# A change to a kernel

A Trainium2 kernel in Tile for eight cores. Each change is traced through the code before it is run; then its result is given, and at the end why.

## The inputs

From the reference program:

~~~python
D_MODEL = 1024
BATCH = 1
SEQ = 512
DEPTH = 1
MEM_LEN = 256
CONV_CH = 512
CONV_GROUPS = 8
CONV_WIDTH = 3
MOBA_HEADS = 8
MOBA_HEAD_DIM = 64
MOBA_WIDTH = MOBA_HEADS * MOBA_HEAD_DIM
MOBA_BLOCK = 256
MOBA_TOPK = 3
MOBA_QCHUNK = 16
MEM_HEADS = 4
MEM_HEAD_DIM = 128
MEM_WIDTH = MEM_HEADS * MEM_HEAD_DIM
N_BRANCH = 3
IN_SPLITS = [CONV_CH, CONV_CH, CONV_CH, MOBA_WIDTH, MOBA_WIDTH, MOBA_WIDTH, MEM_WIDTH,
             D_MODEL, D_MODEL, D_MODEL]
IN_COLS = sum(IN_SPLITS)
D_FF = 2816
FFN_CONV_WIDTH = 3
EPS = 1e-6
kernel_name = "hybrid_gated_conv_moba_memxattn_block"
_drawn_inputs = setup_float32
def setup_float32(seed: int = 0) -> dict:
    key = jax.random.key(0)
    ks = jax.random.split(key, 24)
    nrm = lambda k, shape, scale: jax.random.normal(k, shape, jnp.float32) * scale
    D = D_MODEL
    return {
        "x": nrm(ks[0], (BATCH, SEQ, D), 1.0),
        "mem": nrm(ks[1], (BATCH, MEM_LEN, D), 1.0),
        "g_mix": 1.0 + nrm(ks[2], (D,), 0.02),
        "w_in": nrm(ks[3], (D, IN_COLS), D ** -0.5),
        "b_gate": nrm(ks[4], (N_BRANCH * D,), 0.02),
        "conv_w": nrm(ks[5], (CONV_WIDTH, CONV_CH), CONV_WIDTH ** -0.5),
        "conv_b": nrm(ks[6], (CONV_CH,), 0.02),
        "moba_q_gain": 1.0 + nrm(ks[7], (MOBA_HEAD_DIM,), 0.02),
        "moba_k_gain": 1.0 + nrm(ks[8], (MOBA_HEAD_DIM,), 0.02),
        "g_mem": 1.0 + nrm(ks[9], (D,), 0.02),
        "w_mem_kv": nrm(ks[10], (D, 2 * MEM_WIDTH), D ** -0.5),
        "memq_gain": 1.0 + nrm(ks[11], (MEM_HEAD_DIM,), 0.02),
        "memk_gain": 1.0 + nrm(ks[12], (MEM_HEAD_DIM,), 0.02),
        "w_br_conv": nrm(ks[13], (CONV_CH, D), CONV_CH ** -0.5),
        "w_br_moba": nrm(ks[14], (MOBA_WIDTH, D), MOBA_WIDTH ** -0.5),
        "w_br_mem": nrm(ks[15], (MEM_WIDTH, D), MEM_WIDTH ** -0.5),
        "w_o": nrm(ks[16], (D, D), D ** -0.5),
        "g_ffn": 1.0 + nrm(ks[17], (D,), 0.02),
        "w_up": nrm(ks[18], (D, 2 * D_FF), D ** -0.5),
        "ffn_conv_w": nrm(ks[19], (FFN_CONV_WIDTH, D_FF), FFN_CONV_WIDTH ** -0.5),
        "ffn_conv_b": nrm(ks[20], (D_FF,), 0.02),
        "w_down": nrm(ks[21], (D_FF, D), D_FF ** -0.5),
    }
def setup_float32(seed=0):
    import zlib
    import numpy as np
    out = dict(_drawn_inputs(seed))
    spreads = {}
    factors = {'g_mix': 2.931,
     'b_gate': 8.0,
     'conv_b': 21.052,
     'moba_q_gain': 25.127,
     'moba_k_gain': 30.624,
     'g_mem': 8.0,
     'memq_gain': 8.0,
     'memk_gain': 8.0,
     'g_ffn': 14.063,
     'ffn_conv_b': 19.57}
    for name, (base, spread) in spreads.items():
        noise = np.random.default_rng([zlib.crc32(name.encode()), seed]).standard_normal(out[name].shape)
        drawn = base * np.exp(spread * noise) if base else spread * noise
        out[name] = __import__('jax').numpy.asarray(drawn.astype(out[name].dtype))
    for name, factor in factors.items():
        out[name] = (out[name] * factor).astype(out[name].dtype)
    return out
def setup_inputs():
    return {k: jnp.asarray(v).astype(jnp.bfloat16) for k, v in setup_float32(0).items()}
~~~

## The kernel

This version passes the check below.

~~~python
from concourse import mybir
import concourse.bass as bass
from concourse.masks import make_identity
BF = mybir.dt.bfloat16
F32 = mybir.dt.float32
ALU = mybir.AluOpType
ACT = mybir.ActivationFunctionType
AX = mybir.AxisListType
EPS = 1e-6
ALL = ("core_a", "core_b", "hbm")
PAIR = ("core_a", "core_b")
def input_shard_spec():
    return {
        "conv_w": (None, ALL),
        "conv_b": (ALL,),
        "w_br_conv": (None, ALL),
        "w_br_moba": (None, ALL),
        "w_br_mem": (None, ALL),
        "w_o": (None, "hbm"),
        "ffn_conv_w": (None, ALL),
        "ffn_conv_b": (ALL,),
        "w_down": (None, "hbm"),
    }
def kernel(tc, ins, outs):
    nc = tc.nc
    V, A, P, T, S = nc.vector, nc.scalar, nc.gpsimd, nc.tensor, nc.sync
    NF = (128, 128, 96)
    with tc.sbuf_pool(name="sb", bufs=1) as sb, tc.psum_pool(name="ps", bufs=8) as pp:
        pid = nc.partition_id()
        pj = pid % 2
        pt = pid // 2
        def ps(shape, dt=F32, tag="A"):
            return pp.tile(shape, dt, name="ps" + tag, tag=tag, bufs={"A": 4, "B": 2, "C": 2}[tag])
        def st(shape, dt, name, tag=None):
            return sb.tile(shape, dt, name=name, tag=tag or name)
        E = mybir.EngineType
        window = []
        def ld(out, in_, size, cap=1100):
            ins_ = S.dma_start(out, in_).ins
            tot = size
            for n_, sz in reversed(window):
                tot += sz
                if tot > cap:
                    tc.add_manual_dep(ins_, n_.name, mybir.DependencyInfo(mybir.DependencyClass.Sync,
                                      mybir.DependencyReason.DATA), reason="load pacing")
                    break
            window.append((ins_, size))
        def ldk(tile, c0, src, n, kc, rate):
            for k in range(0, 8, kc):
                ld(tile[:, k:k + kc, c0:c0 + n], src[:, k:k + kc, :], kc * n * 256 * rate // 1024)
        epst = st([128, 1], F32, "epst")
        V.memset(epst[:], EPS)
        zz = st([128, 512], BF, "zz")
        V.memset(zz[:], 0.0)
        nhalf = st([128, 4], F32, "nhalf")
        V.memset(nhalf[:], -0.5)
        prow0 = st([18, 128], BF, "prow0")
        V.memset(prow0[:], 0.0)
        prow = st([16, 128], BF, "prow")
        V.memset(prow[:], 0.0)
        lnw = st([128, 1], F32, "lnw")
        A.activation(lnw[:], epst[:], ACT.Exp)
        A.dma_start(prow0[0:8, :], ins["g_mix"][:].rearrange("(k p) -> k p", p=128))
        x_sb = st([128, 4, 1024], BF, "x_sb")
        for i in range(4):
            ld(x_sb[:, i, :], ins["x"][0, 128 * i:128 * i + 128, :], 256, 1100)
        A.dma_start(prow0[8:16, :], ins["g_mem"][:].rearrange("(k p) -> k p", p=128))
        A.dma_start(prow0[16:17, 0:64], ins["moba_q_gain"][:][None, :])
        A.dma_start(prow0[17:18, 0:64], ins["moba_k_gain"][:][None, :])
        w_in = ins["w_in"]
        def win(c0, n):
            return w_in[:, bass.ds(c0, n)].rearrange("(k p) c -> p k c", p=128)
        wqkv = st([128, 8, 192], BF, "wqkv")
        for j in range(3):
            ld(wqkv[:, :, 64 * j:64 * j + 64], win(pid * 64 + (1536 + 512 * j), 64), 256)
        mem_sb = st([128, 2, 1024], BF, "mem_sb")
        for i in range(2):
            ld(mem_sb[:, i, :], ins["mem"][0, 128 * i:128 * i + 128, :], 256)
        S.dma_start(prow[0:1, :], ins["memq_gain"][:][None, :])
        S.dma_start(prow[1:2, :], ins["memk_gain"][:][None, :])
        wm = st([128, 8, 256], BF, "wm")
        for j in range(2):
            ldk(wm, 128 * j, ins["w_mem_kv"][:, bass.ds(pt * 128 + 512 * j, 128)].rearrange("(k p) c -> p k c", p=128), 128, 4, 2)
            if j == 0:
                S.dma_start(prow[2:5, 0:64], ins["conv_w"][:, :])
                S.dma_start(prow[5:6, 0:64], ins["conv_b"][:][None, :])
            else:
                S.dma_start(prow[6:9, :], ins["b_gate"][:].rearrange("(g c) -> g c", g=3)[:, bass.ds(pid * 128, 128)])
                S.dma_start(prow[9:13, :], ins["g_ffn"][:].rearrange("(j k p) -> k j p", p=128, j=2)[:, bass.ds(pj, 1), :])
        wqm = st([128, 8, 128], BF, "wqm")
        ldk(wqm, 0, win(pt * 128 + 3072, 128), 128, 4, 2)
        wcv = st([128, 8, 192], BF, "wcv")
        for s_, j in enumerate((1, 2, 0)):
            ld(wcv[:, :, 64 * s_:64 * s_ + 64], win(pid * 64 + 512 * j, 64), 256)
        wbm = st([128, 4, 128], BF, "wbm")
        wbc = st([128, 4, 128], BF, "wbc")
        wbe = st([128, 4, 128], BF, "wbe")
        wg = st([128, 8, 384], BF, "wg")
        ldk(wg, 128, win(pid * 128 + (3584 + 1024), 128), 128, 4, 2)
        for q in range(4):
            ld(wbm[:, q, :], ins["w_br_moba"][:, :].rearrange("(r q p) c -> q r p c", q=4, p=16)[q], 64)
        ldk(wg, 0, win(pid * 128 + 3584, 128), 128, 4, 2)
        for q in range(4):
            ld(wbc[:, q, :], ins["w_br_conv"][:, :].rearrange("(r q p) c -> q r p c", q=4, p=16)[q], 64)
        ldk(wg, 256, win(pid * 128 + (3584 + 2048), 128), 128, 4, 2)
        ld(wbe[:], ins["w_br_mem"][:, :].rearrange("(k p) c -> p k c", p=128), 256)
        x_my = st([128, 512], BF, "x_my")
        ld(x_my[:], ins["x"][0, bass.ds(pt * 128, 128), bass.ds(pj * 512, 512)], 128)
        prf = st([4, 352], BF, "prf")
        S.dma_start(prf[0:3, :], ins["ffn_conv_w"][:, :])
        S.dma_start(prf[3:4, :], ins["ffn_conv_b"][:][None, :])
        wo = st([128, 8, 512], BF, "wo")
        ldk(wo, 0, ins["w_o"][:, :].rearrange("(k p) c -> p k c", p=128), 512, 2, 1)
        wu = st([128, 8, 704], BF, "wu")
        for j in range(2):
            ldk(wu, 352 * j, ins["w_up"][:, bass.ds(pid * 352 + 2816 * j, 352)].rearrange("(k p) c -> p k c", p=128), 352, 2, 1)
        wd = []
        wdv = ins["w_down"][:, :].rearrange("(r q) c -> q r c", q=352)
        for i in range(3):
            w = st([NF[i], 8, 512], BF, f"wd{i}")
            ldk(w, 0, wdv[128 * i:128 * i + NF[i]], 512, 2, 1)
            wd.append(w)
        idb = st([128, 128], BF, "idb")
        make_identity(nc, idb[:])
        maskb = st([128, 128], BF, "maskb")
        P.memset(maskb[:], 0.0)
        P.affine_select(out=maskb[:], in_=maskb[:], compare_op=ALU.is_ge, fill=-1e30, base=0,
                        pattern=[[-1, 128]], channel_multiplier=1)
        ones = st([128, 1], BF, "ones")
        idf = st([128, 128], F32, "idf")
        id2 = st([128, 128], BF, "id2")
        xT = st([128, 8, 512], BF, "xT")
        ycv = st([64, 512], BF, "ycv")
        ymm = st([128, 256], BF, "ymm")
        ymo = st([64, 512], BF, "ymo")
        ycv_all = st([128, 4, 512], BF, "ycv_all")
        ymm_all = st([128, 8, 256], BF, "ymm_all")
        ymo_all = st([128, 4, 512], BF, "ymo_all")
        mg = st([128, 4, 2, 128], BF, "mg")
        mg_all = st([128, 8, 128], BF, "mg_all")
        x2t = st([128, 4, 128], BF, "x2t")
        x2g = st([128, 4, 128], BF, "x2g")
        xa = [st([128, 8, 256], BF, f"xa{h}") for h in range(2)]
        ssp = st([128, 1], F32, "ssp")
        ss_all = st([128, 8, 1], F32, "ss_all")
        hd = [st([NF[i], 4, 2, 128], BF, f"hd{i}") for i in range(3)]
        hd_all = [st([NF[i], 8, 128], BF, f"hd_all{i}") for i in range(3)]
        ob = [st([128, 256], BF, f"ob{h}") for h in range(2)]
        ob_all = [st([128, 8, 256], BF, f"ob_all{h}") for h in range(2)]
        recv = [ycv_all, ymm_all, ymo_all, mg_all, *xa, ss_all, *hd_all, *ob_all]
        with tc.collective(replica_groups=[list(range(8))], shared_outs=[r[:] for r in recv], sems=len(recv)) as cc, \
                tc.manual_schedule(engines={E.SP}):
            def send(idx, out_ap, in_ap, **kw):
                inc = cc.remote_dma_broadcast_einops(out_ap, in_ap, remote_sem=cc.sems[idx], **kw)
                cc.wait_inc(cc.sems[idx], inc, acquire=[recv[idx][:]])
            def send64(idx, out, y):
                inc = 0
                for q in range(4):
                    inc += cc.remote_dma_broadcast_einops(out[:, q, :], y[16 * q:16 * q + 16, :], remote_sem=cc.sems[idx],
                                                          repeat="R p t -> S (R p) t")
                cc.wait_inc(cc.sems[idx], inc, acquire=[out[:]])
            def rsq(o, i, scale, n):
                V.tensor_scalar(o, i, scale, EPS, op0=ALU.mult, op1=ALU.add)
                P.tensor_tensor(o, o, nhalf[:, 0:n], op=ALU.pow)
            def keepwarm(n, m=512):
                w_ = ps([128, 512], tag="C")
                for _ in range(n):
                    T.matmul(w_[:, 0:m], lhsT=zz[:, 0:128], rhs=zz[:, 0:m], start=True, stop=True)
            keepwarm(7)
            junk = st([128, 512], BF, "junk")
            junk2 = st([128, 512], BF, "junk2")
            ssa = st([128, 4], F32, "ssa")
            ssb = st([128, 4], F32, "ssb")
            rstd = st([128, 4], F32, "rstd")
            dg = [st([128, 128], BF, f"dg{i}") for i in range(4)]
            pv0 = st([128, 18], F32, "pv0")
            gqk = st([128, 1], F32, "gqk")
            def stat(src, i, a_, b_, r_):
                A.activation(junk[:], src[:, i, 0:512], ACT.Square, scale=1.0 / 32, accum_out=a_[:, i:i + 1])
                V.scalar_tensor_tensor(junk2[:], src[:, i, 512:1024], 1.0 / 1024, src[:, i, 512:1024],
                                       op0=ALU.mult, op1=ALU.mult, accum_out=b_[:, i:i + 1])
                V.scalar_tensor_tensor(r_[:, i:i + 1], a_[:, i:i + 1], EPS, b_[:, i:i + 1], op0=ALU.add, op1=ALU.add)
            def xstat(i):
                stat(x_sb, i, ssa, ssb, rstd)
                P.tensor_tensor(rstd[:, i:i + 1], rstd[:, i:i + 1], nhalf[:, 0:1], op=ALU.pow)
            def xdg(i):
                V.tensor_scalar(dg[i][:], idb[:], rstd[:, i:i + 1], None, op0=ALU.mult)
            def xtr(h):
                r = []
                for kk in range(4):
                    pt_ = ps([128, 2, 256], tag="A" if h == 0 else ("B" if kk < 2 else "C"))
                    r.append(pt_)
                    for k2 in range(2):
                        for ii in range(2):
                            T.matmul(pt_[:, k2, 128 * ii:128 * ii + 128],
                                     lhsT=x_sb[:, 2 * h + ii, 256 * kk + 128 * k2:256 * kk + 128 * k2 + 128],
                                     rhs=dg[2 * h + ii][:], start=True, stop=True)
                return r
            def xev(h, r, kk):
                for k2 in range(2):
                    k = 2 * kk + k2
                    o_ = xT[:, k, 256 * h:256 * h + 256]
                    if k2 == 0:
                        V.tensor_scalar(o_, r[kk][:, k2, :], pv0[:, k:k + 1], None, op0=ALU.mult)
                    else:
                        A.activation(o_, r[kk][:, k2, :], ACT.Copy, scale=pv0[:, k:k + 1])
            xstat(0)
            xstat(1)
            xdg(0)
            pst0 = ps([128, 18], BF, "B")
            T.transpose(pst0[:], prow0[:], idb[0:18, 0:18])
            V.tensor_copy(pv0[:], pst0[:])
            xstat(2)
            xdg(1)
            r0 = xtr(0)
            xstat(3)
            xdg(2)
            xev(0, r0, 0)
            xev(0, r0, 1)
            xdg(3)
            r1 = xtr(1)
            xev(0, r0, 2)
            xev(0, r0, 3)
            V.tensor_copy(idf[:], idb[:])
            for kk in range(4):
                xev(1, r1, kk)
            V.tensor_tensor(gqk[:], pv0[:, 16:17], pv0[:, 17:18], op=ALU.mult)
            def moba():
                qk = st([128, 4, 128], F32, "qk")
                vsb = st([128, 4, 64], BF, "vsb")
                sqq = st([128, 4, 128], F32, "sqq")
                ssq = st([128, 8], F32, "ssq")
                rq = st([128, 8], F32, "rq")
                qT = st([64, 512], F32, "qT")
                kT = st([64, 512], F32, "kT")
                pqs = []
                def qkv(h):
                    pq = ps([128, 2, 192])
                    pqs.append(pq)
                    for ii in range(2):
                        i = 2 * h + ii
                        for k in range(8):
                            T.matmul(pq[:, ii, :], lhsT=xT[:, k, 128 * i:128 + 128 * i], rhs=wqkv[:, k, :],
                                     start=(k == 0), stop=(k == 7))
                    hs = slice(2 * h, 2 * h + 2)
                    h4 = slice(4 * h, 4 * h + 4)
                    A.activation(sqq[:, hs, :], pq[:, :, 0:128], ACT.Square)
                    V.tensor_reduce(ssq[:, h4].rearrange("p (i s) -> p i s", s=2),
                                    sqq[:, hs, :].rearrange("p i (s d) -> p i s d", s=2), axis=AX.X, op=ALU.add)
                    rsq(rq[:, h4], ssq[:, h4], 1.0 / 64, 4)
                pqT = ps([64, 512])
                pkT = ps([64, 512])
                def tr(h):
                    hs = slice(2 * h, 2 * h + 2)
                    h4 = slice(4 * h, 4 * h + 4)
                    pq = pqs[h]
                    V.tensor_tensor(qk[:, hs, :].rearrange("p i (s d) -> p i s d", s=2),
                                    pq[:, :, 0:128].rearrange("p i (s d) -> p i s d", s=2),
                                    rq[:, h4].rearrange("p (i s) -> p i s", s=2).unsqueeze(3).to_broadcast([128, 2, 2, 64]),
                                    op=ALU.mult)
                    A.copy(vsb[:, hs, :], pq[:, :, 128:192])
                    for i in (2 * h, 2 * h + 1):
                        T.transpose(pkT[:, 128 * i:128 * i + 128], qk[:, i, 64:128], idf[:])
                    for i in (2 * h, 2 * h + 1):
                        T.transpose(pqT[:, 128 * i:128 * i + 128], qk[:, i, 0:64], idf[:])
                    A.copy(kT[:, 256 * h:256 * h + 256], pkT[:, 256 * h:256 * h + 256])
                    V.tensor_scalar(qT[:, 256 * h:256 * h + 256], pqT[:, 256 * h:256 * h + 256], gqk[0:64, :], None, op0=ALU.mult)
                pr_ = st([128, 4, 512], BF, "probs")
                mx = st([128, 4], F32, "mx")
                sm = st([128, 4], F32, "sm")
                dd = [st([128, 128], BF, f"dd{i}") for i in range(4)]
                sc = {}
                def score(i):
                    n = 128 * (i + 1)
                    s_ = sc[i] = ps([128, 512])
                    T.matmul(s_[:, 0:n], lhsT=qT[:, 128 * i:128 * i + 128], rhs=kT[:, 0:n], start=True, stop=False)
                    T.matmul(s_[:, n - 128:n], lhsT=idb[:], rhs=maskb[:], start=False, stop=True)
                def smax(i):
                    n = 128 * (i + 1)
                    V.tensor_reduce(mx[:, i:i + 1], sc[i][:, 0:n], axis=AX.X, op=ALU.max)
                    V.tensor_scalar(mx[:, i:i + 1], mx[:, i:i + 1], -0.125, None, op0=ALU.mult)
                    A.activation(pr_[:, i, 0:n], sc[i][:, 0:n], ACT.Exp, bias=mx[:, i:i + 1], scale=0.125,
                                 accum_out=sm[:, i:i + 1])
                def diag(i):
                    V.reciprocal(sm[:, i:i + 1], sm[:, i:i + 1])
                    V.tensor_scalar(dd[i][:], idb[:], sm[:, i:i + 1], None, op0=ALU.mult)
                pTs = st([128, 4, 512], BF, "pTs")
                tt = {}
                def ptr(i):
                    t_ = tt[i] = ps([128, 512])
                    for j in range(i + 1):
                        T.matmul(t_[:, 128 * j:128 * j + 128], lhsT=pr_[:, i, 128 * j:128 * j + 128], rhs=dd[i][:],
                                 start=True, stop=True)
                def pev(i):
                    n = 128 * (i + 1)
                    m_ = 128 * ((i + 1) // 2)
                    if m_:
                        A.copy(pTs[:, i, 0:m_], tt[i][:, 0:m_])
                    V.tensor_copy(pTs[:, i, m_:n], tt[i][:, m_:n])
                def pvm(py, o, i):
                    for j in range(i + 1):
                        T.matmul(py[:, o:o + 128], lhsT=vsb[:, j, :], rhs=pTs[:, i, 128 * j:128 * j + 128],
                                 start=(j == 0), stop=(j == i))
                qkv(0)
                yield
                qkv(1)
                yield
                tr(0)
                yield
                tr(1)
                yield
                score(0)
                score(1)
                smax(0)
                smax(1)
                yield
                score(2)
                score(3)
                smax(2)
                diag(0)
                diag(1)
                yield
                ptr(0)
                ptr(1)
                smax(3)
                pev(0)
                pev(1)
                yield
                diag(2)
                ptr(2)
                pev(2)
                yield
                py = ps([64, 512])
                for i in range(3):
                    pvm(py, 128 * i, i)
                diag(3)
                ptr(3)
                pev(3)
                V.tensor_copy(ymo[:, 0:384], py[:, 0:384])
                pvm(py, 384, 3)
                V.tensor_copy(ymo[:, 384:512], py[:, 384:512])
                send64(2, ymo_all, ymo)
                yield
            pv = st([128, 16], F32, "pv")
            gmm = st([128, 1], F32, "gmm")
            g2 = st([128, 4], F32, "g2")
            hb = st([128, 3], F32, "hb")
            dcv = [st([64, 64], BF, f"dcv{j}") for j in range(3)]
            def params():
                pst = ps([128, 16], BF, "C")
                T.transpose(pst[:], prow[:], idb[0:16, 0:16])
                V.tensor_copy(pv[:], pst[:])
                V.tensor_tensor(gmm[:], pv[:, 0:1], pv[:, 1:2], op=ALU.mult)
                V.tensor_scalar(g2[:], pv[:, 9:13], 0.5, None, op0=ALU.mult)
                V.tensor_scalar(hb[:], pv[:, 6:9], 0.5, None, op0=ALU.mult)
                for j in range(3):
                    V.tensor_scalar(dcv[j][:], idb[0:64, 0:64], pv[0:64, 2 + j:3 + j], None, op0=ALU.mult)
                V.tensor_scalar(id2[:], idb[:], 2.0, None, op0=ALU.mult)
                V.memset(ones[:], 1.0)
                yield
            def memattn():
                sma = st([128, 2], F32, "sma")
                smb = st([128, 2], F32, "smb")
                rstm = st([128, 2], F32, "rstm")
                dm = [st([128, 128], BF, f"dm{i}") for i in range(2)]
                for i in range(2):
                    stat(mem_sb, i, sma, smb, rstm)
                P.tensor_tensor(rstm[:], rstm[:], nhalf[:, 0:2], op=ALU.pow)
                yield
                for i in range(2):
                    V.tensor_scalar(dm[i][:], idb[:], rstm[:, i:i + 1], None, op0=ALU.mult)
                mT = st([128, 8, 256], BF, "mT")
                for kk in range(4):
                    t_ = ps([128, 2, 256], tag="B")
                    for k2 in range(2):
                        k = 2 * kk + k2
                        for i in range(2):
                            T.matmul(t_[:, k2, 128 * i:128 * i + 128], lhsT=mem_sb[:, i, 128 * k:128 * k + 128], rhs=dm[i][:],
                                     start=True, stop=True)
                        if k2 == 0:
                            V.tensor_scalar(mT[:, k, :], t_[:, k2, :], pv0[:, 8 + k:9 + k], None, op0=ALU.mult)
                        else:
                            A.activation(mT[:, k, :], t_[:, k2, :], ACT.Copy, scale=pv0[:, 8 + k:9 + k])
                    if kk % 2 == 1:
                        yield
                pkv = ps([128, 2, 256], tag="B")
                for i in range(2):
                    for k in range(8):
                        T.matmul(pkv[:, i, :], lhsT=mT[:, k, 128 * i:128 * i + 128], rhs=wm[:, k, :], start=(k == 0), stop=(k == 7))
                sqm = st([128, 4, 128], F32, "sqm")
                sskq = st([128, 4], F32, "sskq")
                rkq = st([128, 4], F32, "rkq")
                vm = st([128, 2, 128], BF, "vm")
                kq = st([128, 4, 128], F32, "kq")
                def norm(s_, p_):
                    hs = slice(2 * s_, 2 * s_ + 2)
                    A.activation(sqm[:, hs, :], p_[:, :, 0:128], ACT.Square)
                    V.tensor_reduce(sskq[:, hs], sqm[:, hs, :], axis=AX.X, op=ALU.add)
                    rsq(rkq[:, hs], sskq[:, hs], 1.0 / 128, 2)
                def app(s_, p_):
                    hs = slice(2 * s_, 2 * s_ + 2)
                    V.tensor_tensor(kq[:, hs, :], p_[:, :, 0:128], rkq[:, hs].unsqueeze(2).to_broadcast([128, 2, 128]), op=ALU.mult)
                norm(0, pkv)
                yield
                pqm = ps([128, 2, 128], tag="B")
                for i in range(2):
                    for k in range(8):
                        T.matmul(pqm[:, i, :], lhsT=xT[:, k, bass.ds(pj * 256 + 128 * i, 128)], rhs=wqm[:, k, :],
                                 start=(k == 0), stop=(k == 7))
                norm(1, pqm)
                yield
                pkq = ps([128, 2, 256], tag="C")
                kqT = st([128, 2, 256], F32, "kqT")
                app(0, pkv)
                A.copy(vm[:], pkv[:, :, 128:256])
                for i in range(2):
                    T.transpose(pkq[:, 0, 128 * i:128 * i + 128], kq[:, i, :], idf[:])
                A.copy(kqT[:, 0, :], pkq[:, 0, :])
                yield
                app(1, pqm)
                for i in range(2, 4):
                    T.transpose(pkq[:, 1, 128 * (i - 2):128 * (i - 2) + 128], kq[:, i, :], idf[:])
                V.tensor_scalar(kqT[:, 1, :], pkq[:, 1, :], gmm[:], None, op0=ALU.mult)
                yield
                psm = ps([128, 2, 256], tag="B")
                for i in range(2):
                    T.matmul(psm[:, i, :], lhsT=kqT[:, 1, 128 * i:128 * i + 128], rhs=kqT[:, 0, :], start=True, stop=True)
                mxm = st([128, 2], F32, "mxm")
                smm = st([128, 2], F32, "smm")
                pm = st([128, 2, 256], BF, "pm")
                isq = float(128 ** -0.5)
                V.tensor_reduce(mxm[:], psm[:], axis=AX.X, op=ALU.max)
                V.tensor_scalar(mxm[:], mxm[:], -isq, None, op0=ALU.mult)
                for i in range(2):
                    A.activation(pm[:, i, :], psm[:, i, :], ACT.Exp, bias=mxm[:, i:i + 1], scale=isq, accum_out=smm[:, i:i + 1])
                yield
                V.reciprocal(smm[:], smm[:])
                dn = [st([128, 128], BF, f"dn{i}") for i in range(2)]
                for i in range(2):
                    V.tensor_scalar(dn[i][:], idb[:], smm[:, i:i + 1], None, op0=ALU.mult)
                ptm = ps([128, 2, 256], tag="B")
                for j in range(2):
                    for i in range(2):
                        T.matmul(ptm[:, j, 128 * i:128 * i + 128], lhsT=pm[:, i, 128 * j:128 * j + 128], rhs=dn[i][:],
                                 start=True, stop=True)
                yield
                pmT = st([128, 2, 256], BF, "pmT")
                V.tensor_copy(pmT[:, 0, :], ptm[:, 0, :])
                A.copy(pmT[:, 1, :], ptm[:, 1, :])
                pym = ps([128, 256], tag="B")
                for j in range(2):
                    T.matmul(pym[:], lhsT=vm[:, j, :], rhs=pmT[:, j, :], start=(j == 0), stop=(j == 1))
                V.tensor_copy(ymm[:], pym[:])
                send(1, ymm_all[:], ymm[:], repeat="R p t -> S p R t")
                yield
            def conv():
                cs = st([64, 512], F32, "cs")
                bs = st([64, 512], F32, "bs")
                u = st([64, 514], BF, "u")
                V.memset(u[:, 0:2], 0.0)
                pc = ps([128, 512], tag="C")
                for k in range(8):
                    T.matmul(pc[:], lhsT=wcv[:, k, 0:128], rhs=xT[:, k, :], start=(k == 0), stop=(k == 7))
                A.copy(cs[:], pc[0:64, :])
                V.tensor_tensor(u[:, 2:514], cs[:], pc[64:128, :], op=ALU.mult)
                yield
                pb_ = ps([64, 512], tag="C")
                for k in range(8):
                    T.matmul(pb_[:], lhsT=wcv[:, k, 128:192], rhs=xT[:, k, :], start=(k == 0), stop=(k == 7))
                A.copy(bs[:], pb_[:])
                py = ps([64, 512], tag="A")
                for j in range(3):
                    T.matmul(py[:], lhsT=dcv[j][:], rhs=u[:, j:j + 512], start=(j == 0), stop=(j == 2))
                V.scalar_tensor_tensor(ycv[:], py[:], pv[0:64, 5:6], bs[:], op0=ALU.add, op1=ALU.mult)
                send64(0, ycv_all, ycv)
                yield
            th = {}
            def gates():
                for g in (1, 0, 2):
                    pg = ps([128, 512], tag="C")
                    for k in range(8):
                        T.matmul(pg[:], lhsT=wg[:, k, 128 * g:128 * g + 128], rhs=xT[:, k, :], start=(k == 0), stop=(k == 7))
                    z = st([128, 512], F32, f"z{g}")
                    A.activation(z[:], pg[:], ACT.Tanh, bias=hb[:, g:g + 1], scale=0.5)
                    th[g] = z
                    yield
            acc = st([128, 512], F32, "acc")
            tmp = st([128, 512], F32, "tmp")
            tmp2 = st([128, 512], F32, "tmp2")
            def branch(g, wt, rhs, o):
                pb_ = ps([128, 512])
                for k in range(4):
                    T.matmul(pb_[:], lhsT=wt[:, k, :], rhs=rhs(k), start=(k == 0), stop=(k == 3))
                V.scalar_tensor_tensor(o[:], th[g][:], 1.0, pb_[:], op0=ALU.add, op1=ALU.mult)
            gens = {"m": moba(), "e": memattn(), "c": conv(), "g": gates(), "p": params()}
            for ch in "m m e m m e m e p m e m e m e m e c e c e e e g g g".replace(" ", ""):
                next(gens[ch], None)
            for it in "mecgp":
                for _ in gens[it]:
                    pass
            branch(1, wbm, lambda k: ymo_all[:, k, :], acc)
            branch(0, wbc, lambda k: ycv_all[:, k, :], tmp)
            V.tensor_tensor(acc[:], acc[:], tmp[:], op=ALU.add)
            branch(2, wbe, lambda k: ymm_all[:, 2 * k:2 * k + 2, :], tmp2)
            v4 = lambda ap: ap.rearrange("p (t f) -> p t f", t=4)
            V.tensor_tensor(mg[:, :, 0, :], v4(acc[:]), v4(tmp2[:]), op=ALU.add)
            A.copy(mg[:, :, 1, :], mg[:, :, 0, :])
            send(3, mg_all[:], mg[:].rearrange("p t j f -> p (t j) f"), rearrange="R p S f -> S p R f")
            A.activation(lnw[:], lnw[:], ACT.Silu)
            pf = ps([128, 3, 4], BF, "C")
            for i in range(3):
                T.transpose(pf[0:NF[i], i, :], prf[:, 128 * i:128 * i + NF[i]], idb[0:4, 0:4])
            fv = st([128, 3, 4], F32, "fv")
            V.tensor_copy(fv[:, 0:2, :], pf[:, 0:2, :])
            V.tensor_copy(fv[0:96, 2, :], pf[0:96, 2, :])
            dfc = st([128, 3, 3, 128], BF, "dfc")
            for i in range(3):
                n = NF[i]
                for j in range(3):
                    V.tensor_scalar(dfc[0:n, i, j, 0:n], idb[0:n, 0:n], fv[0:n, i, j:j + 1], None, op0=ALU.mult)
            pxs = [ps([128, 2, 128]) for _ in range(2)]
            sq2 = st([128, 4, 128], BF, "sq2")
            for h in range(2):
                for i2 in range(2):
                    i = 2 * h + i2
                    T.matmul(pxs[h][:, i2, :], lhsT=x_my[:, 128 * i:128 * i + 128], rhs=id2[:], start=(i2 == 0), stop=False)
            for h in range(2):
                px = pxs[h]
                hs = slice(2 * h, 2 * h + 2)
                for i2 in range(2):
                    i = 2 * h + i2
                    for r in range(8):
                        T.matmul(px[:, i2, :], lhsT=wo[:, r, 128 * i:128 * i + 128], rhs=mg_all[:, r, :], start=False, stop=(i2 == 1 and r == 7))
                A.activation(x2g[:, 2 * h, :], px[:, 0, :], ACT.Copy, scale=g2[:, 2 * h:2 * h + 1])
                V.tensor_scalar(x2g[:, 2 * h + 1, :], px[:, 1, :], g2[:, 2 * h + 1:2 * h + 2], None, op0=ALU.mult)
                send(4 + h, xa[h][:], x2g[:, hs, :].rearrange("p i t -> p (i t)"), repeat="R p f -> S p R f")
                A.activation(sq2[:, hs, :], px[:], ACT.Square, scale=0.5)
                V.tensor_scalar(x2t[:, hs, :], px[:], 0.5, None, op0=ALU.mult)
            pss = ps([128, 1], tag="B")
            for i in range(4):
                T.matmul(pss[:], lhsT=sq2[:, i, :], rhs=ones[:, 0:1], start=(i == 0), stop=(i == 3))
            V.tensor_copy(ssp[:], pss[:])
            send(6, ss_all[:], ssp[:], repeat="R p f -> S p R f")
            pxm = ps([128, 512], tag="C")
            for i in range(4):
                T.matmul(pxm[:, 128 * i:128 * i + 128], lhsT=x2t[:, i, :], rhs=idb[:], start=True, stop=True)
            x2m = st([128, 512], F32, "x2m", tag="z0")
            A.copy(x2m[:], pxm[:])
            def xk(h, jj, i2):
                return xa[h][:].rearrange("p (t j) f -> p t j f", j=2)[:, :, jj, 128 * i2:128 * i2 + 128]
            def up(p_, c0, n, h):
                for jj in range(2):
                    for i2 in range(2):
                        k = 4 * jj + 2 * h + i2
                        T.matmul(p_[:], lhsT=wu[:, k, c0:c0 + n], rhs=xk(h, jj, i2),
                                 start=(h == 0 and jj == 0 and i2 == 0), stop=(h == 1 and jj == 1 and i2 == 1))
            pa = [ps([NF[i], 512]) for i in range(3)]
            for i in range(3):
                up(pa[i], 128 * i, NF[i], 0)
            up(pa[0], 0, NF[0], 1)
            rc = st([128, 4], F32, "rc")
            V.tensor_reduce(rc[:], ss_all[:, :, 0].rearrange("p (t j) -> p t j", j=2), axis=AX.X, op=ALU.add)
            rsq(rc[:], rc[:], 1.0 / 1024, 4)
            rcm = st([128, 1], F32, "rcm")
            V.tensor_copy(rcm[:], rc[:, bass.ds(pt, 1)])
            prb = ps([128, 512])
            for i in range(4):
                T.matmul(prb[:, 128 * i:128 * i + 128], lhsT=rc[:, i:i + 1].to_broadcast([128, 128]), rhs=idf[:],
                         start=True, stop=True)
            rb2 = st([128, 512], F32, "rb2", tag="z1")
            A.copy(rb2[:], prb[:])
            a_ = [st([NF[i], 514], BF, f"a{i}") for i in range(3)]
            s_ = [st([NF[i], 512], BF, f"s{i}") for i in range(3)]
            for i in range(3):
                if i:
                    up(pa[i], 128 * i, NF[i], 1)
                V.memset(a_[i][:, 0:2], 0.0)
                V.tensor_tensor(a_[i][:, 2:514], pa[i][:], rb2[0:NF[i], :], op=ALU.mult)
            pbs = []
            def taps(i):
                n = NF[i]
                pt_ = ps([n, 512], tag="C")
                for j in range(3):
                    T.matmul(pt_[:], lhsT=dfc[0:n, i, j, 0:n], rhs=a_[i][:, j:j + 512], start=(j == 0), stop=(j == 2))
                A.activation(s_[i][:], pt_[:], ACT.Silu, bias=fv[0:n, i, 3:4])
            def bproj(i):
                n = NF[i]
                pb_ = ps([n, 512], tag="AB"[i % 2])
                pbs.append(pb_)
                for h in range(2):
                    up(pb_, 352 + 128 * i, n, h)
            def hid(i):
                V.tensor_tensor(hd[i][:, :, 0, :], v4(s_[i][:]), v4(pbs[i][:]), op=ALU.mult)
                V.tensor_copy(hd[i][:, :, 1, :], hd[i][:, :, 0, :])
                send(7 + i, hd_all[i][:], hd[i][:].rearrange("p t j f -> p (t j) f"), rearrange="R p S f -> S p R f")
            taps(0)
            bproj(0)
            taps(1)
            hid(0)
            bproj(1)
            taps(2)
            hid(1)
            bproj(2)
            hid(2)
            pd = [ps([128, 256], tag="AC"[h]) for h in range(2)]
            for i in range(3):
                for h in range(2):
                    for r in range(8):
                        T.matmul(pd[h][:], lhsT=hd_all[i][:, r, :], rhs=wd[i][:, r, 256 * h:256 * h + 256],
                                 start=(i == 0 and r == 0), stop=(i == 2 and r == 7))
            ov = outs[0][0].rearrange("(t p) (j h f) -> h p t j f", p=128, j=2, h=2)
            for h in range(2):
                V.scalar_tensor_tensor(ob[h][:], pd[h][:], rcm[:], x2m[:, 256 * h:256 * h + 256], op0=ALU.mult, op1=ALU.add)
                send(10 + h, ob_all[h][:], ob[h][:], repeat="R p f -> S p R f")
            for h in range(2):
                for t in range(4):
                    S.dma_start(ov[h][:, t], ob_all[h][:, 2 * t:2 * t + 2, :])
~~~

## The check

Each version is built for the chip and then run in the instruction-level simulator with its race detector on. The run must end, and the outputs must be finite and agree with the reference within bounds. A version can fail by a data race, a semaphore race, a deadlock, NaN or inf, wrong values, a read of memory that it has not written, or a refusal by the build. The simulator fills memory that was never written with NaN and refuses most reads of bytes that still belong to an earlier tile. Tile gives a tile its slot at its first write; tiles of one tag take their slots in the order in which the code first writes them, while other ready work may be reordered; a deadlock over slots is found when the kernel is built.

## Change 1, to the kernel above

~~~diff
--- before.py
+++ after.py
@@ -54,7 +54,7 @@
         V.memset(zz[:], 0.0)
         nhalf = st([128, 4], F32, "nhalf")
         V.memset(nhalf[:], -0.5)
-        prow0 = st([18, 128], BF, "prow0")
+        prow0 = st([16, 128], BF, "prow0")
         V.memset(prow0[:], 0.0)
         prow = st([16, 128], BF, "prow")
         V.memset(prow[:], 0.0)
@@ -64,9 +64,10 @@
         x_sb = st([128, 4, 1024], BF, "x_sb")
         for i in range(4):
             ld(x_sb[:, i, :], ins["x"][0, 128 * i:128 * i + 128, :], 256, 1100)
-        A.dma_start(prow0[8:16, :], ins["g_mem"][:].rearrange("(k p) -> k p", p=128))
-        A.dma_start(prow0[16:17, 0:64], ins["moba_q_gain"][:][None, :])
-        A.dma_start(prow0[17:18, 0:64], ins["moba_k_gain"][:][None, :])
+        S.dma_start(prow0[8:16, :], ins["g_mem"][:].rearrange("(k p) -> k p", p=128))
+        gq = st([128, 2, 64], BF, "gq")
+        S.dma_start(gq[:, 0, :], ins["moba_q_gain"][:].partition_broadcast(128))
+        S.dma_start(gq[:, 1, :], ins["moba_k_gain"][:].partition_broadcast(128))
         w_in = ins["w_in"]
         def win(c0, n):
             return w_in[:, bass.ds(c0, n)].rearrange("(k p) c -> p k c", p=128)
@@ -76,8 +77,9 @@
         mem_sb = st([128, 2, 1024], BF, "mem_sb")
         for i in range(2):
             ld(mem_sb[:, i, :], ins["mem"][0, 128 * i:128 * i + 128, :], 256)
-        S.dma_start(prow[0:1, :], ins["memq_gain"][:][None, :])
-        S.dma_start(prow[1:2, :], ins["memk_gain"][:][None, :])
+        gm = st([128, 2, 128], BF, "gm")
+        S.dma_start(gm[:, 0, :], ins["memq_gain"][:].partition_broadcast(128))
+        S.dma_start(gm[:, 1, :], ins["memk_gain"][:].partition_broadcast(128))
         wm = st([128, 8, 256], BF, "wm")
         for j in range(2):
             ldk(wm, 128 * j, ins["w_mem_kv"][:, bass.ds(pt * 128 + 512 * j, 128)].rearrange("(k p) c -> p k c", p=128), 128, 4, 2)
@@ -127,7 +129,6 @@
         P.affine_select(out=maskb[:], in_=maskb[:], compare_op=ALU.is_ge, fill=-1e30, base=0,
                         pattern=[[-1, 128]], channel_multiplier=1)
         ones = st([128, 1], BF, "ones")
-        idf = st([128, 128], F32, "idf")
         id2 = st([128, 128], BF, "id2")
         xT = st([128, 8, 512], BF, "xT")
         ycv = st([64, 512], BF, "ycv")
@@ -162,19 +163,19 @@
             def rsq(o, i, scale, n):
                 V.tensor_scalar(o, i, scale, EPS, op0=ALU.mult, op1=ALU.add)
                 P.tensor_tensor(o, o, nhalf[:, 0:n], op=ALU.pow)
-            def keepwarm(n, m=512):
+            def keepwarm(n, rhs=None):
                 w_ = ps([128, 512], tag="C")
                 for _ in range(n):
-                    T.matmul(w_[:, 0:m], lhsT=zz[:, 0:128], rhs=zz[:, 0:m], start=True, stop=True)
-            keepwarm(7)
+                    T.matmul(w_[:], lhsT=zz[:, 0:128], rhs=zz[:] if rhs is None else rhs, start=True, stop=True)
+            keepwarm(20)
             junk = st([128, 512], BF, "junk")
             junk2 = st([128, 512], BF, "junk2")
             ssa = st([128, 4], F32, "ssa")
             ssb = st([128, 4], F32, "ssb")
             rstd = st([128, 4], F32, "rstd")
             dg = [st([128, 128], BF, f"dg{i}") for i in range(4)]
-            pv0 = st([128, 18], F32, "pv0")
-            gqk = st([128, 1], F32, "gqk")
+            pv0 = st([128, 16], F32, "pv0")
+            gqk = st([128, 64], F32, "gqk")
             def stat(src, i, a_, b_, r_):
                 A.activation(junk[:], src[:, i, 0:512], ACT.Square, scale=1.0 / 32, accum_out=a_[:, i:i + 1])
                 V.scalar_tensor_tensor(junk2[:], src[:, i, 512:1024], 1.0 / 1024, src[:, i, 512:1024],
@@ -207,8 +208,8 @@
             xstat(0)
             xstat(1)
             xdg(0)
-            pst0 = ps([128, 18], BF, "B")
-            T.transpose(pst0[:], prow0[:], idb[0:18, 0:18])
+            pst0 = ps([128, 16], BF, "B")
+            T.transpose(pst0[:], prow0[:], idb[0:16, 0:16])
             V.tensor_copy(pv0[:], pst0[:])
             xstat(2)
             xdg(1)
@@ -221,18 +222,17 @@
             r1 = xtr(1)
             xev(0, r0, 2)
             xev(0, r0, 3)
-            V.tensor_copy(idf[:], idb[:])
             for kk in range(4):
                 xev(1, r1, kk)
-            V.tensor_tensor(gqk[:], pv0[:, 16:17], pv0[:, 17:18], op=ALU.mult)
+            V.tensor_tensor(gqk[:], gq[:, 0, :], gq[:, 1, :], op=ALU.mult)
             def moba():
                 qk = st([128, 4, 128], F32, "qk")
                 vsb = st([128, 4, 64], BF, "vsb")
                 sqq = st([128, 4, 128], F32, "sqq")
                 ssq = st([128, 8], F32, "ssq")
                 rq = st([128, 8], F32, "rq")
-                qT = st([64, 512], F32, "qT")
-                kT = st([64, 512], F32, "kT")
+                hl = st([128, 4, 5, 64], BF, "hl")
+                qkT = st([128, 3, 512], BF, "qkT")
                 pqs = []
                 def qkv(h):
                     pq = ps([128, 2, 192])
@@ -248,8 +248,6 @@
                     V.tensor_reduce(ssq[:, h4].rearrange("p (i s) -> p i s", s=2),
                                     sqq[:, hs, :].rearrange("p i (s d) -> p i s d", s=2), axis=AX.X, op=ALU.add)
                     rsq(rq[:, h4], ssq[:, h4], 1.0 / 64, 4)
-                pqT = ps([64, 512])
-                pkT = ps([64, 512])
                 def tr(h):
                     hs = slice(2 * h, 2 * h + 2)
                     h4 = slice(4 * h, 4 * h + 4)
@@ -258,13 +256,21 @@
                                     pq[:, :, 0:128].rearrange("p i (s d) -> p i s d", s=2),
                                     rq[:, h4].rearrange("p (i s) -> p i s", s=2).unsqueeze(3).to_broadcast([128, 2, 2, 64]),
                                     op=ALU.mult)
+                    V.tensor_tensor(qk[:, hs, 0:64], qk[:, hs, 0:64], gqk[:].unsqueeze(1).to_broadcast([128, 2, 64]), op=ALU.mult)
+                    qk4 = qk[:, hs, :].rearrange("p i (s d) -> p i s d", s=2)
+                    hi = hl[:, hs, 0:4, :].rearrange("p i (s w) d -> p i s w d", s=2)
+                    A.copy(hi[:, :, :, 0, :], qk4)
+                    V.tensor_tensor(hi[:, :, :, 1, :], qk4, hi[:, :, :, 0, :], op=ALU.subtract)
+                    A.copy(hl[:, hs, 4, :], qk[:, hs, 0:64])
                     A.copy(vsb[:, hs, :], pq[:, :, 128:192])
-                    for i in (2 * h, 2 * h + 1):
-                        T.transpose(pkT[:, 128 * i:128 * i + 128], qk[:, i, 64:128], idf[:])
-                    for i in (2 * h, 2 * h + 1):
-                        T.transpose(pqT[:, 128 * i:128 * i + 128], qk[:, i, 0:64], idf[:])
-                    A.copy(kT[:, 256 * h:256 * h + 256], pkT[:, 256 * h:256 * h + 256])
-                    V.tensor_scalar(qT[:, 256 * h:256 * h + 256], pqT[:, 256 * h:256 * h + 256], gqk[0:64, :], None, op0=ALU.mult)
+                    pT = ps([128, 3, 256], BF)
+                    for ii in range(2):
+                        i = 2 * h + ii
+                        T.transpose(pT[:, 0, 128 * ii:128 * ii + 128], hl[:, i, 0:2, :].rearrange("p w d -> p (w d)"), idb[:])
+                        T.transpose(pT[:, 1, 128 * ii:128 * ii + 128], hl[:, i, 2:4, :].rearrange("p w d -> p (w d)"), idb[:])
+                        T.transpose(pT[:, 2, 128 * ii:128 * ii + 128], hl[:, i, 1:5:3, :], idb[:])
+                    V.tensor_copy(qkT[:, 0:2, 256 * h:256 * h + 256], pT[:, 0:2, :])
+                    A.copy(qkT[:, 2, 256 * h:256 * h + 256], pT[:, 2, :])
                 pr_ = st([128, 4, 512], BF, "probs")
                 mx = st([128, 4], F32, "mx")
                 sm = st([128, 4], F32, "sm")
@@ -273,7 +279,8 @@
                 def score(i):
                     n = 128 * (i + 1)
                     s_ = sc[i] = ps([128, 512])
-                    T.matmul(s_[:, 0:n], lhsT=qT[:, 128 * i:128 * i + 128], rhs=kT[:, 0:n], start=True, stop=False)
+                    T.matmul(s_[:, 0:n], lhsT=qkT[:, 0, 128 * i:128 * i + 128], rhs=qkT[:, 1, 0:n], start=True, stop=False)
+                    T.matmul(s_[:, 0:n], lhsT=qkT[:, 2, 128 * i:128 * i + 128], rhs=qkT[:, 1, 0:n], start=False, stop=False)
                     T.matmul(s_[:, n - 128:n], lhsT=idb[:], rhs=maskb[:], start=False, stop=True)
                 def smax(i):
                     n = 128 * (i + 1)
@@ -342,7 +349,7 @@
                 send64(2, ymo_all, ymo)
                 yield
             pv = st([128, 16], F32, "pv")
-            gmm = st([128, 1], F32, "gmm")
+            gmm = st([128, 128], F32, "gmm")
             g2 = st([128, 4], F32, "g2")
             hb = st([128, 3], F32, "hb")
             dcv = [st([64, 64], BF, f"dcv{j}") for j in range(3)]
@@ -350,7 +357,7 @@
                 pst = ps([128, 16], BF, "C")
                 T.transpose(pst[:], prow[:], idb[0:16, 0:16])
                 V.tensor_copy(pv[:], pst[:])
-                V.tensor_tensor(gmm[:], pv[:, 0:1], pv[:, 1:2], op=ALU.mult)
+                V.tensor_tensor(gmm[:], gm[:, 0, :], gm[:, 1, :], op=ALU.mult)
                 V.tensor_scalar(g2[:], pv[:, 9:13], 0.5, None, op0=ALU.mult)
                 V.tensor_scalar(hb[:], pv[:, 6:9], 0.5, None, op0=ALU.mult)
                 for j in range(3):
@@ -409,22 +416,30 @@
                                  start=(k == 0), stop=(k == 7))
                 norm(1, pqm)
                 yield
-                pkq = ps([128, 2, 256], tag="C")
-                kqT = st([128, 2, 256], F32, "kqT")
-                app(0, pkv)
+                khl = st([128, 2, 4, 128], BF, "khl")
+                kqT = st([128, 2, 2, 256], BF, "kqT")
+                def hilo(s_, p_):
+                    app(s_, p_)
+                    hs = slice(2 * s_, 2 * s_ + 2)
+                    if s_ == 1:
+                        V.tensor_tensor(kq[:, hs, :], kq[:, hs, :], gmm[:].unsqueeze(1).to_broadcast([128, 2, 128]), op=ALU.mult)
+                    A.copy(khl[:, 0, hs, :], kq[:, hs, :])
+                    V.tensor_tensor(khl[:, 1, hs, :], kq[:, hs, :], khl[:, 0, hs, :], op=ALU.subtract)
+                    pT = ps([128, 2, 256], BF, tag="B")
+                    for w in range(2):
+                        for i in range(2):
+                            T.transpose(pT[:, w, 128 * i:128 * i + 128], khl[:, w, 2 * s_ + i, :], idb[:])
+                    (V.tensor_copy if s_ else A.copy)(kqT[:, s_, :, :], pT[:])
                 A.copy(vm[:], pkv[:, :, 128:256])
-                for i in range(2):
-                    T.transpose(pkq[:, 0, 128 * i:128 * i + 128], kq[:, i, :], idf[:])
-                A.copy(kqT[:, 0, :], pkq[:, 0, :])
-                yield
-                app(1, pqm)
-                for i in range(2, 4):
-                    T.transpose(pkq[:, 1, 128 * (i - 2):128 * (i - 2) + 128], kq[:, i, :], idf[:])
-                V.tensor_scalar(kqT[:, 1, :], pkq[:, 1, :], gmm[:], None, op0=ALU.mult)
+                hilo(0, pkv)
+                yield
+                hilo(1, pqm)
                 yield
                 psm = ps([128, 2, 256], tag="B")
                 for i in range(2):
-                    T.matmul(psm[:, i, :], lhsT=kqT[:, 1, 128 * i:128 * i + 128], rhs=kqT[:, 0, :], start=True, stop=True)
+                    for n_, (wq_, wk_) in enumerate(((0, 0), (1, 0), (0, 1))):
+                        T.matmul(psm[:, i, :], lhsT=kqT[:, 1, wq_, 128 * i:128 * i + 128], rhs=kqT[:, 0, wk_, :],
+                                 start=(n_ == 0), stop=(n_ == 2))
                 mxm = st([128, 2], F32, "mxm")
                 smm = st([128, 2], F32, "smm")
                 pm = st([128, 2, 256], BF, "pm")
@@ -491,11 +506,12 @@
                 pb_ = ps([128, 512])
                 for k in range(4):
                     T.matmul(pb_[:], lhsT=wt[:, k, :], rhs=rhs(k), start=(k == 0), stop=(k == 3))
+                next(gens["g"], None)
                 V.scalar_tensor_tensor(o[:], th[g][:], 1.0, pb_[:], op0=ALU.add, op1=ALU.mult)
             gens = {"m": moba(), "e": memattn(), "c": conv(), "g": gates(), "p": params()}
-            for ch in "m m e m m e m e p m e m e m e m e c e c e e e g g g".replace(" ", ""):
+            for ch in "m m e m m e m e p m e m e m e m e c e c e e e".replace(" ", ""):
                 next(gens[ch], None)
-            for it in "mecgp":
+            for it in "mecp":
                 for _ in gens[it]:
                     pass
             branch(1, wbm, lambda k: ymo_all[:, k, :], acc)
@@ -504,8 +520,9 @@
             branch(2, wbe, lambda k: ymm_all[:, 2 * k:2 * k + 2, :], tmp2)
             v4 = lambda ap: ap.rearrange("p (t f) -> p t f", t=4)
             V.tensor_tensor(mg[:, :, 0, :], v4(acc[:]), v4(tmp2[:]), op=ALU.add)
-            A.copy(mg[:, :, 1, :], mg[:, :, 0, :])
+            V.tensor_copy(mg[:, :, 1, :], mg[:, :, 0, :])
             send(3, mg_all[:], mg[:].rearrange("p t j f -> p (t j) f"), rearrange="R p S f -> S p R f")
+            keepwarm(10, mg[:, 0:4, 0, :])
             A.activation(lnw[:], lnw[:], ACT.Silu)
             pf = ps([128, 3, 4], BF, "C")
             for i in range(3):
@@ -563,10 +580,14 @@
             rsq(rc[:], rc[:], 1.0 / 1024, 4)
             rcm = st([128, 1], F32, "rcm")
             V.tensor_copy(rcm[:], rc[:, bass.ds(pt, 1)])
+            rhl = st([128, 2, 4], BF, "rhl")
+            V.tensor_copy(rhl[:, 0, :], rc[:])
+            V.tensor_tensor(rhl[:, 1, :], rc[:], rhl[:, 0, :], op=ALU.subtract)
             prb = ps([128, 512])
             for i in range(4):
-                T.matmul(prb[:, 128 * i:128 * i + 128], lhsT=rc[:, i:i + 1].to_broadcast([128, 128]), rhs=idf[:],
-                         start=True, stop=True)
+                for w in range(2):
+                    T.matmul(prb[:, 128 * i:128 * i + 128], lhsT=rhl[:, w, i:i + 1].to_broadcast([128, 128]), rhs=idb[:],
+                             start=(w == 0), stop=(w == 1))
             rb2 = st([128, 512], F32, "rb2", tag="z1")
             A.copy(rb2[:], prb[:])
             a_ = [st([NF[i], 514], BF, f"a{i}") for i in range(3)]
~~~

### Trace

**Step 1. Hunks in order.**
- `prow0` goes from 18 rows to 16. The `g_mem` load moves to SP, and new `gq` [128,2,64] BF takes the two MoBA gains by partition broadcast.
- New `gm` [128,2,128] replaces rows 0 and 1 of `prow`.
- `idf` is removed.
- `keepwarm` takes an `rhs` (tag C); the first call grows from 7 to 20.
- `pv0` becomes 16 columns, `gqk` [128,64], `pst0` [128,16].
- MoBA: `qT`, `kT`, `pqT` and `pkT` go. `hl` [128,4,5,64] BF, `qkT` [128,3,512] BF and per-half `pT` (tag A) come; the score becomes three matmuls.
- `gmm` becomes [128,128].
- Memory attention: `khl`, `kqT` BF, `hilo` with `pT` on tag B, three matmuls per `psm` half; `pkq` (tag C) goes.
- `branch` advances `gens["g"]`; the drain list loses g.
- The `mg` copy moves to Vector; `keepwarm(10, mg...)` is added.
- `rhl` [128,2,4] BF splits `rc` for `prb`.

**Step 2. Who writes the parameter bytes?** `V.memset(prow0[:], 0.0)` covers 16 rows, then two DMAs fill 0:8 and 8:16. The transpose uses `idb[0:16, 0:16]` into [128,16]. The readers are `pv0[:, k]` (0..7) and `pv0[:, 8 + k]` (8..15), so nothing reads column 16. In `prow`, rows 0 and 1 stay zero from the memset and rows 2..12 are still loaded; `pv` columns 0 and 1 have no reader left. `gq` is filled in both planes before `gqk`, and `gm` in both planes before `gmm`. The DMAs have equal dtypes at both ends, and a repeated source is allowed.

**Step 3. Does any reader of `idf` remain?** Its former readers were the MoBA transposes, the memory transposes and `prb`. All three now name `idb`; `pxm` already did. No name is left dangling.

**Step 4. MoBA split, by index.** For h=0, `hs`=0:2. `hi` views slots 0..3 as (s,w): slot 0 q-high, 1 q-low, 2 k-high, 3 k-low. `A.copy(hl[:, hs, 4, :], ...)` writes slot 4, q-high. All five are written before the transposes, through tracked tiles.

The first transpose puts q-high on partitions 0–63 and q-low on 64–127. The second puts k-high over k-low. The third takes `1:5:3`, slots 1 and 4: q-low over q-high. The first score matmul gives qh·kh + ql·kl and the second ql·kh + qh·kl, so all four products are present. The gain is applied to q over d before the split, which equals the old per-partition factor.

Magnitudes: `gqk` is near 770, so scaled logits have a spread near 770. Two bf16 parts leave about 2^-17 relative per element, so the logit error is around a hundredth at most, small beside that spread.

**Step 5. Is the third transpose's operand legal?** `hl[:, i, 1:5:3, :]` is [128,2,64] with steps 192 and 1, and cannot be merged to 128 columns. Partitions come from dim 0 and the later dims step along the row, as the Trainium skill's SBUF page requires. Whether the builder's transpose takes a three-dimensional input is not shown in the printed lines. This remains a small risk, not a finding.

**Step 6. PSUM writes of 2-byte transposes.** `pT` is 3·256·2 = 1536 B, within one bank. Each output is 128 contiguous bf16 starting at a multiple of 256 B. The Trainium skill's PSUM page warns that such transposes write aligned pairs and clear the bank's bits; here runs are even and aligned, and nothing in `pT` accumulates. The memory `pT` is 1024 B with the same alignment. Output dtype equals input dtype.

**Step 7. Tag A slots (4).** First writes run `r0`×4, `pq0`, `pq1`, `pT0`, `pT1`, then `s0..s3`. `pq0` is last read by `A.copy(vsb...)`, issued before `score(0)`. `pq1` and the `pT` tiles are likewise read before the scores. `s0` therefore gets a slot without waiting on later code. `ptr(0)` follows `smax(0)`, so it does too.

**Step 8. Tag B slots (2).** After `pkv` and `pqm` both slots are taken. `hilo(0, pkv)` needs one for `pT`. `A.copy(vm[:], pkv[:, :, 128:256])` and `app(0, pkv)` both stand before the first transpose, and `norm(0)` is earlier, so `pkv` is released. In `hilo(1, pqm)`, the last read of `pqm` is its `app`, and the first `pT` is read by the preceding copy. `psm` then finds one free. No cycle.

**Step 9. Memory scores.** `kqT[:, 1, wq]` holds q and `kqT[:, 0, wk]` holds k. The triples (0,0), (1,0), (0,1) omit only low·low, about 2^-16 relative. Both `psm` halves share a bank, and the start for i=1 clears its bits. The i=0 group has already issued its third matmul; the Trainium skill's TensorE page says matmuls complete in program order. `gmm` comes from `params()`, run at `p` after three `e` steps, while `hilo(1)` is the seventh. It is written in time.

**Step 10. Gates inside `branch`.** The generator yields g = 1, 0, 2, and branches run 1, 0, 2. In each, `next(gens["g"], None)` executes up to the yield after `th[g] = z`, then the Vector line reads `th[g]`. `pg` is on tag C, `pb_` on A. The wait for `ymo_all` may hold the PE, but every core issues its sends earlier, and those need no gate. `z0` and `z1` are reused by `x2m` and `rb2` after their branch reads.

**Step 11. `keepwarm` with `mg`.** `mg[:, 0:4, 0, :]` is 4·128 = 512 elements into `w_[:]`; the matmul's operand is finite and written by the Vector add. The tile is never read, and tag C passes on to `pf`. `zz` for the first 20 is set by memset.

**Step 12. `rhl`.** Both planes are written before use. For each i, start falls on w=0 and stop on w=1, so out[m,n] = high + low of `rc[n,i]`. Different i write disjoint columns, each group complete before the next start. Step 0 weights lie in the column-step range given for fast weight load.

**Step 13. SBUF bytes.** Growth: gq 256, gm 512, gqk 224, gmm 480, hl 2560, qkT 3072, khl 2048, rhl 32, less idf 512, qT and kT 4096, pv0 32: 4544. The total per partition in 32-byte units:
- loads and constants, through `id2`: 82752
- `xT` through `ob_all`: 58944, making 141696
- statistics and MoBA: 23072, making 164768
- parameters and memory attention: 17120, making 181888
- conv, gates, accumulators: 17440, making 199328
- FFN: 9728, making 209056

The usable space is 224 − 16, about 208 KiB, so about 3,800 B remain. Rounding to 128 B would add about 3040 and still fit.

**Step 14. Engines.** GpSimd gets no PSUM operand. New Vector instructions with bf16 output are elementwise, not accumulations, and each has at most one PSUM input. `V.tensor_copy` and `A.copy` on one `pT` bank are serialised by bank tracking.

**Step 15. Weighing.** No race, slot cycle, unwritten read or wrong index was found. The riskiest new access is the slot pair `1:5:3`, closed for its contents by the copy to slot 4 and the subtraction to slot 1. Residual doubt rests on that operand's shape and on the tight SBUF total. The forecast is a pass.

Verdict before the run: it passes the check (chance of passing: 88 in 100).

### Result

The version was refused by the build.

~~~text
AssertionError: matmul: the stationary operand (lhsT) lowers to [[1280, 128], [192, 2], [1, 64]], which must be a [K, M] pattern with exactly one free dimension (got 3 dims including the partition dim); slice or rearrange lhsT so its free dims merge (the compiler back end: "RHS AP can only have one free dimension")
~~~

## Trying a fix

The message refuses a stationary operand that lowers to [[1280, 128], [192, 2], [1, 64]]. A row of `hl` is 4·5·64 = 1280 elements, and slots 1 and 4 lie 3·64 = 192 apart, so this is the third transpose in `tr`, `hl[:, i, 1:5:3, :]`, a line the change added. A transpose takes its input as `lhsT`, which may have one free dimension; a step of 192 over runs of 64 cannot merge. Step 5 left this open. One repair places q-low beside q-high in both orders while keeping five slots. Order q-high, q-low, q-high, k-low, k-high does so: every transpose takes two adjacent slots, and the one strided view still covers both splits. The other new transposes and the `rhl` operands already have one free dimension.

~~~diff
--- before.py
+++ after.py
@@ -259,15 +259,15 @@
                     V.tensor_tensor(qk[:, hs, 0:64], qk[:, hs, 0:64], gqk[:].unsqueeze(1).to_broadcast([128, 2, 64]), op=ALU.mult)
                     qk4 = qk[:, hs, :].rearrange("p i (s d) -> p i s d", s=2)
-                    hi = hl[:, hs, 0:4, :].rearrange("p i (s w) d -> p i s w d", s=2)
-                    A.copy(hi[:, :, :, 0, :], qk4)
-                    V.tensor_tensor(hi[:, :, :, 1, :], qk4, hi[:, :, :, 0, :], op=ALU.subtract)
-                    A.copy(hl[:, hs, 4, :], qk[:, hs, 0:64])
+                    hi = hl[:, hs, 1:5, :].rearrange("p i (s w) d -> p i s w d", s=2)
+                    A.copy(hi[:, :, :, 1, :], qk4)
+                    V.tensor_tensor(hi[:, :, :, 0, :], qk4, hi[:, :, :, 1, :], op=ALU.subtract)
+                    A.copy(hl[:, hs, 0, :], qk[:, hs, 0:64])
                     A.copy(vsb[:, hs, :], pq[:, :, 128:192])
                     pT = ps([128, 3, 256], BF)
                     for ii in range(2):
                         i = 2 * h + ii
-                        T.transpose(pT[:, 0, 128 * ii:128 * ii + 128], hl[:, i, 0:2, :].rearrange("p w d -> p (w d)"), idb[:])
-                        T.transpose(pT[:, 1, 128 * ii:128 * ii + 128], hl[:, i, 2:4, :].rearrange("p w d -> p (w d)"), idb[:])
-                        T.transpose(pT[:, 2, 128 * ii:128 * ii + 128], hl[:, i, 1:5:3, :], idb[:])
+                        T.transpose(pT[:, 0, 128 * ii:128 * ii + 128], hl[:, i, 1:3, :].rearrange("p w d -> p (w d)"), idb[:])
+                        T.transpose(pT[:, 1, 128 * ii:128 * ii + 128], hl[:, i, 3:5, :].rearrange("p w d -> p (w d)"), idb[:])
+                        T.transpose(pT[:, 2, 128 * ii:128 * ii + 128], hl[:, i, 0:2, :].rearrange("p w d -> p (w d)"), idb[:])
                     V.tensor_copy(qkT[:, 0:2, 256 * h:256 * h + 256], pT[:, 0:2, :])
                     A.copy(qkT[:, 2, 256 * h:256 * h + 256], pT[:, 2, :])
~~~

Each transpose now reads 128 adjacent elements, so its operand merges to one free dimension. The first score matmul gives ql·kl + qh·kh and the second qh·kl + ql·kh, the same four products. All five slots are written before they are read, and no tile grows. The remaining risk lies in code the build had not reached: the memory split, the gates inside `branch`, and an SBUF total with about 3.8 KB left. A pass is likely. Chance of passing: 86 in 100.

The patched version passed the check.

The pass confirms that the build accepts the adjacent slots and that the reordered split gives values within bounds. The patch cures the fault: all three transposes remain, and all four high and low products stay in the score. The change's other hunks passed only together, none alone, and the patched version was not run on a chip.

## Why change 1 failed

The deciding rule, one free dimension for a matmul's stationary operand, comes from the message. The Trainium skill's TensorE page gives a transpose as `out = in.T @ identity`, so the data is the stationary operand. Before the change the rule was met: the MoBA transposes took `qk[:, i, 64:128]` and `qk[:, i, 0:64]`, each one contiguous run of a row.

On a chip. The build refuses this version, so no program exists and nothing reaches a chip.

The trace in hindsight. Step 5 reached the exact operand, found its steps, and noted that they "cannot be merged to 128 columns". It then left the point as "a small risk, not a finding", resting on the SBUF page, by which later dims step along the row. That page's rule concerns partitions, not how many free dimensions lhsT may have. The printed code held a hint: the two transposes beside it flatten their slices with `.rearrange("p w d -> p (w d)")`, and this one, which could not be flattened, did not. Step 15 closed the slice "for its contents", kept a doubt over its shape and still forecast a pass.

The slot and bank reasoning of steps 7 to 9 agrees with the pass of the patched version, which keeps those lines.

To carry over. When a change feeds a transpose or a matmul without `perf_mode=DoubleRow` a slice with several free dimensions as the stationary operand, compute its steps and see that all free dimensions merge into one; between two neighbouring dimensions larger than 1, the outer step must equal the inner count times the inner step.
